# A change to a kernel

A Trainium2 kernel in raw Bass. Each change is traced through the code before it is run; then its result is given, and at the end why.

## The inputs

From the reference program:

~~~python
D_MODEL = 1024
BATCH = 1
SEQ = 512
DEPTH = 2
GRID_W = 64
CTX_LEN = 256
HEAD_DIM = 64
MIX_WIDTH = D_MODEL
ATT_WIDTH = MIX_WIDTH // 2
RET_WIDTH = MIX_WIDTH // 4
FOURIER_WIDTH = MIX_WIDTH - ATT_WIDTH - RET_WIDTH
ATT_Q_HEADS = ATT_WIDTH // HEAD_DIM
ATT_KV_HEADS = ATT_Q_HEADS // 4
ATT_GROUP = ATT_Q_HEADS // ATT_KV_HEADS
KV_WIDTH = ATT_KV_HEADS * HEAD_DIM
WINDOW = 128
BLOCK = 128
RET_HEADS = RET_WIDTH // HEAD_DIM
RET_CHUNK = 128
FOURIER_GROUPS = 4
FOURIER_DIM = FOURIER_WIDTH // FOURIER_GROUPS
PROJ_SIZES = (ATT_WIDTH, KV_WIDTH, KV_WIDTH, RET_WIDTH, RET_WIDTH, RET_WIDTH, RET_WIDTH, RET_WIDTH, FOURIER_WIDTH)
PROJ_WIDTH = ATT_WIDTH + 2 * KV_WIDTH + 5 * RET_WIDTH + FOURIER_WIDTH
D_FF = 4 * D_MODEL
N_MOD = 6
ROPE_BASE = 10000.0
EPS = 1e-6
NEG_INF = -1e30
kernel_name = 'hybrid_parallel_heads_dit_block'
_drawn_inputs = setup_inputs
def setup_inputs(seed: int = 0) -> dict:
    key = jax.random.key(seed)
    ks = jax.random.split(key, 20)
    f32 = jnp.float32
    def nrm(k, shape, scale):
        return jax.random.normal(k, shape, f32) * scale
    base_logit = jnp.asarray(np.log(2.0 ** (5 + np.arange(RET_HEADS)) - 1.0), f32)
    return {
        'x': nrm(ks[0], (BATCH, SEQ, D_MODEL), 1.0),
        'c': nrm(ks[1], (BATCH, D_MODEL), 1.0),
        'ctx': nrm(ks[2], (BATCH, CTX_LEN, D_MODEL), 1.0),
        'c_ctx': nrm(ks[3], (D_MODEL,), 1.0),
        'w_mod': nrm(ks[4], (DEPTH, D_MODEL, N_MOD * D_MODEL), 0.5 * D_MODEL ** -0.5),
        'b_mod': nrm(ks[5], (DEPTH, N_MOD * D_MODEL), 0.01),
        'norm1_g': 1.0 + nrm(ks[6], (DEPTH, D_MODEL), 0.01),
        'norm2_g': 1.0 + nrm(ks[7], (DEPTH, D_MODEL), 0.01),
        'w_in': nrm(ks[8], (DEPTH, D_MODEL, PROJ_WIDTH), D_MODEL ** -0.5),
        'w_out': nrm(ks[9], (DEPTH, MIX_WIDTH, D_MODEL), MIX_WIDTH ** -0.5),
        'q_norm_g': 1.0 + nrm(ks[10], (DEPTH, HEAD_DIM), 0.01),
        'k_norm_g': 1.0 + nrm(ks[11], (DEPTH, HEAD_DIM), 0.01),
        'attn_sink': nrm(ks[12], (DEPTH, ATT_Q_HEADS), 0.5),
        'ret_decay_logit': base_logit[None, None, :] + nrm(ks[13], (DEPTH, 2, RET_HEADS), 0.1),
        'ret_gn_g': 1.0 + nrm(ks[14], (DEPTH, RET_WIDTH), 0.01),
        'fourier_w': nrm(ks[15], (DEPTH, FOURIER_GROUPS, FOURIER_DIM, FOURIER_DIM), FOURIER_DIM ** -0.5),
        'w_ff1': nrm(ks[16], (DEPTH, D_MODEL, D_FF), D_MODEL ** -0.5),
        'w_ff2': nrm(ks[17], (DEPTH, D_FF, D_MODEL), D_FF ** -0.5),
    }
def setup_inputs(seed=0):
    import zlib
    import numpy as np
    out = dict(_drawn_inputs(seed))
    spreads = {}
    factors = {'norm1_g': 8.0,
     'norm2_g': 8.0,
     'q_norm_g': 8.0,
     'k_norm_g': 8.0,
     'attn_sink': 8.0,
     'ret_gn_g': 8.0}
    for name, (base, spread) in spreads.items():
        noise = np.random.default_rng([zlib.crc32(name.encode()), seed]).standard_normal(out[name].shape)
        drawn = base * np.exp(spread * noise) if base else spread * noise
        out[name] = jnp.asarray(drawn.astype(out[name].dtype))
    for name, factor in factors.items():
        out[name] = (out[name] * factor).astype(out[name].dtype)
    return out
~~~

## The kernel

This version passes the check below. Parts that the changes do not touch are left out, as marked.

~~~python
import concourse.bass as bass
from concourse import mybir
from contextlib import ExitStack
P = 128
D, DEPTH, LAT, CTX = 1024, 2, 512, 256
KT = D // P
NT, NL = (LAT + CTX) // P, LAT // P
# ... lines 8 to 13 stand in the diff
NCHUNK = DFF // P // CHUNK
UE = 1024
UP, UO, UF = 18, 8, 64
TAIL = 12
BASE = [0, UP + UO + UF + TAIL]
UNITS = 2 * (UP + UO + UF) + TAIL
NMOD = 48
MCH = 512
NST = 5
NSA = 4
# ... lines 24 to 27 left out
T_TMP = T_ROPE + NL * 256
# ... lines 29 to 31 left out
TABLE = T_MASK + 2 * 5 * P
def proj_tiles(layer):
    out = []
    for g, (_, n) in enumerate(GROUPS):
# ... lines 36 to 40 left out
def build(nc, a):
# ... lines 42 to 44 left out
    def sb(name, shape, dt=fp32):
        return stack.enter_context(nc.sbuf_tensor(name, shape, dt))
# ... lines 47 to 55 left out
    (rs,), (Ahi, Alo) = overlay(
        [("ret_scratch", [P, 24, 512], fp32)],
        [("Ahi", [P, KT, COLS], f32r), ("Alo", [P, KT, COLS], f32r)])
    (Xin, rows, modst), (Zc,), (Pb, PTs, AO, klk, modat, matt, kh), (Hhi, Hlo, tmpt), (Shi, Slo), (Pq, Pk, Pr, Pg, Pu) = overlay(
        [("Xin", [P, NT, D], fp32), ("rows", [P, 2, P], fp32),
         ("modst", [P, NST, UE], fp32)],
        [("Zc", [P, 2, 2, CTX], fp32)],
        [("Pb", [P, 2, 640], fp32), ("PTs", [P, 2, 640], fp32), ("AO", [P, 512], fp32), ("klk", [P, NT, 512], f32r),
         ("modat", [P, NSA, UE], fp32), ("matt", [P, 2, 2, MCH], fp32), ("kh", [P, 2, COLS], f32r)],
# ... lines 65 to 68 left out
    PG = [Pq, Pk, Pr, Pg, Pu]
# ... lines 70 to 77 left out
    (qs,), (W3,), (modraw,) = overlay([("qs", [P, 2, 2, 4, P], f32r)], [("W3", [P, 2, UE], f32r)], [("modraw", [P, 2, UE], fp32)])
# ... lines 79 to 89 left out
    ropeg = sb("ropeg", [P, NL, 4, HD])
    decay = sb("decay", [P, 2, 4, P])
    WCS = sb("WCS", [P, 2, 2, P])
    bmodT = sb("bmodT", [P, DEPTH, NMOD])
    parT = sb("parT", [P, 52])
    csil = sb("csil", [P, KT, 2])
    modT = sb("modT", [P, DEPTH, NMOD, 2])
    gs = sb("gs", [P, DEPTH, 2, KT, 2])
    qkg = sb("qkg", [P, 2, HD])
    sinkb = sb("sinkb", [P, DEPTH, 8])
    nsink = sb("nsink", [P, DEPTH, 8])
    dlog = sb("dlog", [P, DEPTH, 8])
    lgt = sb("lgt", [P, 4, 16])
    XQ = sb("XQ", [P, 2, 2, P])
    SD = sb("SD", [P, 2, NT, 2, P])
    lgp = sb("lgp", [P, 2, 2])
    ZE = sb("ZE", [P, 2, 4])
    CD = sb("CD", [P, 2, 2])
    fw = tmpt[:, TMP_W:TMP_W + 2 * HD].rearrange("p (q d) -> p q d", q=2)
    ssq = sb("ssq", [P, NT, 10])
    srt = sb("srt", [P, NT, 10])
    nm = sb("nm", [P, 2, 8])
    den = sb("den", [P, 2, 8])
    esi = sb("esi", [P, 8])
    es = sb("es", [P, 8])
# ... lines 115 to 121 stand in the diff
    psA, psB, psS = pb("psA", 1024), pb("psB", 1024), pb("psS", 1024)
# ... lines 123 to 135 stand in the diff
    modat_in = [stack.enter_context(nc.semaphore(f"modat_in{i}")) for i in range(NSA)]
    modst_in = [stack.enter_context(nc.semaphore(f"modst_in{i}")) for i in range(NST)]
    evac_index, n = {}, 0
    for l in range(DEPTH):
        for g, t, _ in proj_tiles(l):
            n += 2 if g == 2 else 1
            evac_index[l, g, t] = n
    TT = [NT, NL]
    CW = [COLS, LAT]
    LATENT, CONTEXT, BOTH = (0, LAT), (LAT, COLS), (0, COLS)
    NORMS = [(0, 0, BOTH), (0, 1, LATENT), (0, 1, CONTEXT), (1, 0, LATENT), (1, 0, CONTEXT), (1, 1, LATENT)]
    WIDE_LOW = (3, 4)
    LIN = [0, 128]
    LIN_FF = [16, LIN[1] + 8]
    RES = [0, 88]
    RES_FF = [16, RES[1] + 8]
    HID = [0, 36]
    MOD0 = 16
    MOD1 = 53
    DFT_FIRST = [28, 101]
    MID = 33
    LATE = 41
# ... lines 158 to 178 left out
    def zs_at(s):
        r0 = s * KT * COLS + 6 * COLS
        return rs[:, :, :].rearrange("p a b -> p (a b)")[:, r0:r0 + 2 * COLS].rearrange("p (c n) -> p c n", c=2)[:, :, 0:LAT]
    def kz_at(e):
        return rs[:, e // 2, (e % 2) * 256:(e % 2) * 256 + 256]
    def cent_at(t):
        return rs[:, t % 3, :]
    def sq_at(t):
        return rs[:, 3 + t % 2, :]
    def sum_at(t):
        return rs[:, 5, (t % 2) * 256:(t % 2) * 256 + 256]
    def xq_at(t):
        return rs[:, 12 + t % 2, :]
    def md_at(t, d):
        return rs[:, 14 + 2 * (t % 2) + d, :]
    def kv_at(e):
# ... lines 195 to 209 stand in the diff
        return klk[:, 3 * g:3 * g + 3, 256:512]
    NST_E = 2 * (NT - 1)
    Q_TR = [TR_FIRST[l] + TT[l] + 3 for l in range(DEPTH)]
    def norm_at(j):
        return (Tb, Ab)[j // 2 % 2][:, j % 2, :]
    OUT_PARTS = ((0, 3), (3, 6), (6, 7), (7, 8))
    out_banks = [psS[:, 0:512], psS[:, 512:1024], ps6[:, :], ps7[:, :]]
    sq_sums = Ab[:, 0, :]
    sq_flat = sqb[:, :, :].rearrange("p a b -> p (a b)")
# ... lines 219 to 223 left out
    TAIL0 = UP + UO + 64
    THIRD = BASE[1] + UP + UO + 2
# ... lines 226 to 274 left out
    def _(sp):
        def w_load(u, slot, dst, src, first):
            if not first:
                sp.wait_ge(S["lo_done"], (slot_before(u) if isinstance(u, int) else u - 2) + 1)
            sp.dma_start(dst, src).then_inc(raw_in[slot], 16)
        def m_load(w, slot, dst, src):
            if not isinstance(w, int) or w > MOD0 + 1:
                sp.wait_ge(S["mod_used"], w - 1 - MOD0)
            sp.dma_start(dst, src).then_inc(mod_in[slot], 16)
# ... lines 284 to 289 left out
        def proj_src(l, u):
            g, part = u // 4, u % 4
# ... lines 292 to 299 left out
        def tmp_load(l):
            for i, nme in enumerate(("q_norm_g", "k_norm_g")):
                sp.dma_start(qkg[:, i, :], a[nme][l].partition_broadcast(P)).then_inc(S["tmp_in"], 16)
            sp.dma_start(tmpt[:, 0:TMP_W], a["table"][:, T_TMP:T_MASK]).then_inc(S["tmp_in"], 16)
            for pp in range(2):
                sp.dma_start(fw[:, pp, :], a["fourier_w"][l, 2 * pp:2 * pp + 2].rearrange("g c d -> (g c) d"))\
                    .then_inc(S["tmp_in"], 16)
        con = S["consts_in"]
        sp.dma_start(ident[:, :], a["table"][:, T_ID:T_ID + P]).then_inc(con, 16)
        sp.dma_start(rows[0:96, 0, :], a["b_mod"].rearrange("l (t p) -> (l t) p", p=P)).then_inc(con, 16)
        for i, nme in enumerate(("norm1_g", "norm2_g")):
            sp.dma_start(rows[16 * i:16 * i + 16, 1, :], a[nme].rearrange("l (t p) -> (l t) p", p=P)).then_inc(con, 16)
        sp.dma_start(rows[32:40, 1, :], a["c"].rearrange("o (t p) -> (o t) p", p=P)).then_inc(con, 16)
        sp.dma_start(rows[40:48, 1, :], a["c_ctx"].rearrange("(t p) -> t p", p=P)).then_inc(con, 16)
        sp.dma_start(rows[48:52, 1, :], a["ret_gn_g"].rearrange("l (t p) -> (l t) p", p=P)).then_inc(con, 16)
        def first_mod(i):
            if i >= NST:
                before = i - NST
                sp.wait_ge(S[("mod_first", "mod_pe")[before % 2]], before // 2 + 1)
            w = 8 * (1 - i % 2) + i // 2
            sp.dma_start(modst[:, i % NST, :].rearrange("p (k n) -> p k n", k=2), mod_src(0, w // 4, w % 4)).then_inc(modst_in[i % NST], 16)
        def x_load(half, sem):
            for t in range(NT):
                rows_ = a["x"][0, t * P:(t + 1) * P] if t < NL else a["ctx"][0, (t - NL) * P:(t - NL + 1) * P]
                sp.dma_start(Xin[:, t, half * 512:half * 512 + 512], rows_[:, half * 512:half * 512 + 512]).then_inc(S[sem], 16)
# ... lines 325 to 332 left out
        late_ = S["late_in"]
        sp.dma_start(rope[:, :, :, :].rearrange("p a b c -> p (a b c)"), a["table"][:, T_ROPE:T_TMP]).then_inc(late_, 16)
        sp.dma_start(sinkb[:, :, :], a["attn_sink"].partition_broadcast(P)).then_inc(late_, 16)
        sp.dma_start(dlog[:, :, :], a["ret_decay_logit"].rearrange("l a h -> l (a h)").partition_broadcast(P)).then_inc(late_, 16)
        tmp_load(0)
        def beside(w):
            m_load(w, w % 2, m2(w % 2), mod_src(0, w // 4, w % 4))
        def amid(i):
            if i == 0:
                sp.wait_ge(S["g_cent"], NT)
            if i >= NSA:
                sp.wait_ge(S["mod_used"], MID + i - NSA + 1 - MOD0)
            sp.dma_start(modat[:, i % NSA, :].rearrange("p (k n) -> p k n", k=2), mod_src(0, 7 + i // 4, i % 4)).then_inc(modat_in[i % NSA], 16)
        def late(i):
            w = LATE + i
            m_load(w, w % 2, m2(w % 2), mod_src(0, 9 + i // 4, i % 4))
        for l in range(DEPTH):
            u0 = BASE[l]
            for u in range(UP):
                dst = (r2 if u < 16 else r4)((u0 + u) % 2)
                if u0 + u >= 2:
                    w_load(u0 + u, (u0 + u) % 2, dst, proj_src(l, u), False)
                if l == 0 and 4 <= u < 16:
                    beside(12 + u)
            wo = a["w_out"][l].rearrange("(k p) n -> p k n", p=P)
# ... lines 358 to 372 stand in the diff
                    sp.wait_ge(S["sc_ready"], l * NT + TT[l])
                    for i in (0, 1):
                        sp.dma_start(masks[:, i, :], a["table"][:, T_MASK + i * 5 * P:T_MASK + (i + 1) * 5 * P]).then_inc(S[("mask_even", "mask_odd")[i]], 16)
                if l and u == 3:
                    w_load(THIRD, 2, raws[2].rearrange("p (k n) -> p k n", k=8), ff1_src(l, 2), False)
                w_load(u0 + UP + u, (u0 + UP + u) % 2, r8((u0 + UP + u) % 2), wo[:, :, u * P:(u + 1) * P], False)
                if l == 0 and u == 3:
                    for i in range(8):
                        amid(i)
                    sp.wait_ge(S["lin_ready"], 1)
# ... lines 383 to 387 left out
            uf = u0 + UP + UO
# ... lines 389 to 408 left out
            if l == 0:
                sp.wait_ge(S["lin_ready"], UO)
# ... lines 411 to 420 left out
            for i, (w, c, k) in enumerate(last):
                u = uf + 60 + i
                x = raws[slot_of(u)]
                if u == TAIL0:
                    sp.wait_ge(S["mod_evac"], 24)
# ... lines 426 to 429 left out
        for m0, m1 in OUT_PARTS:
            sp.wait_ge(S["out_a"], m1)
            sp.dma_start(a["out"][0].rearrange("(t p) d -> p t d", p=P)[:, :, m0 * P:m1 * P], outs[:, :, m0 * P:m1 * P]).then_inc(S["stored"], 16)
        sp.wait_ge(S["stored"], 16 * len(OUT_PARTS))
    @blk.gpsimd
    def _(pool):
        nc.gpsimd.memset(WCS[:, :, :, :], 0.0).then_inc(S["pool_init"], 1)
        nc.gpsimd.memset(ones[:, :], 1.0).then_inc(S["pool_init"], 1)
        nc.gpsimd.memset(epst[:, :], EPS).then_inc(S["pool_init"], 1)
        nc.gpsimd.memset(SD[:, :, :, :, :], 0.0).then_inc(S["sd_zero"], 1)
        def low_parts(u0, u1):
            with pool.Fori(u0 // 2, u1 // 2) as i:
                for s in range(2):
                    pool.wait_ge(S["hi_done"], i * 2 + s + 1)
                    nc.gpsimd.tensor_tensor(Wlo[:, s, :], raw[:, s, :], Whi[:, s, :], ALU.subtract).then_inc(S["lo_done"], 1)
        def low_part(u):
            pool.wait_ge(S["hi_done"], u + 1)
            nc.gpsimd.tensor_tensor(Wlo[:, u % 2, :], raw[:, u % 2, :], Whi[:, u % 2, :], ALU.subtract).then_inc(S["lo_done"], 1)
        steps = [0, 0]
        def rotate(v, t, ready, out_sem):
            pool.wait_ge(S["p_ready"], ready)
# ... lines 451 to 454 left out
            nc.gpsimd.tensor_tensor(h4(tmp[:, 0:256]), h4(v), c.unsqueeze(1).to_broadcast([P, 4, HD]), ALU.mult).then_inc(S["rot_step"], 1)
            for f in range(2):
                nc.gpsimd.tensor_tensor(halves(tmp[:, 256:512])[:, :, f, :], halves(v)[:, :, 1 - f, :],
                                        sn[:, f, :].unsqueeze(1).to_broadcast([P, 4, HD // 2]), ALU.mult).then_inc(S["rot_step"], 1)
            steps[0] += 3
            pool.wait_ge(S["rot_step"], steps[0])
            nc.gpsimd.tensor_tensor(v, tmp[:, 0:256], tmp[:, 256:512], ALU.add).then_inc(out_sem, 1)
        def norm(n):
            c0, c1 = NORMS[n][2]
            for j in range(1, KT, 2):
                pool.wait_ge(S["a_hi"], 8 * n + j + 1)
                nc.gpsimd.tensor_tensor(Alo[:, j, c0:c1], norm_at(j)[:, c0:c1], Ahi[:, j, c0:c1], ALU.subtract).then_inc(S["a_lo_odd"], 1)
        def mid(i):
            src, acc, part, wd, w = modat[:, i % NSA, :], matt[:, i // 4], i % 4, 20 + i, MID + i - MOD0
            pool.wait_ge(modat_in[i % NSA], 16 * (i // NSA + 1))
            if i:
                pool.wait_ge(S["mod_used"], w)
# ... lines 472 to 474 left out
            nc.gpsimd.tensor_tensor(acc if part == 0 else macc[:, :, :], x[0], col[0], ALU.mult).then_inc(S["mid_step"], 1)
            pool.wait_ge(S["mid_step"], steps[1])
            if part:
                steps[1] += 1
                nc.gpsimd.tensor_tensor(acc, acc, macc[:, :, :], ALU.add).then_inc(S["mid_step"], 1)
                pool.wait_ge(S["mid_step"], steps[1])
            nc.gpsimd.tensor_tensor(macc[:, :, :], x[1], col[1], ALU.mult).then_inc(S["mod_step"], 3)
            pool.wait_ge(S["mod_step"], wd * 3 + 3)
            nc.gpsimd.tensor_tensor(acc, acc, macc[:, :, :], ALU.add).then_inc(S["mod_used"], 1)
        def low_stash(i):
            if i == 0:
                pool.wait_ge(S["mod_used"], MID + 8 - MOD0)
            if i == NSA:
                pool.wait_ge(S["modp_ready"], 7)
            u = UP + 2 + i
            pool.wait_ge(S["hi_done"], u + 1)
            nc.gpsimd.tensor_tensor(Slo[:, i, :], raw[:, u % 2, :], Shi[:, i, :], ALU.subtract).then_inc(S["lo_done"], 1)
        low_parts(0, 2)
        for l in range(DEPTH):
            if l == 0:
                norm(0)
                low_parts(2, 10)
                pool.wait_ge(S["late_in"], 48)
                for i in range(8):
# ... lines 499 to 501 left out
                    rotate(Pk[:, i % 4, 256:512] if i < 4 else Pr[:, i % 4, 0:256], i % 4, evac_index[0, 1 if i < 4 else 2, i % 4],
                           S["rq_ready" if i < 4 else "rk_ready"])
                low_parts(18, UP + 2)
            else:
                low_parts(BASE[1] + 2, BASE[1] + UP + 2)
            pool.wait_ge(S["prep_act"], 15 * (l + 1))
            pool.wait_ge(S["unit_done"], UP * (l + 1))
            for j in range(NT - 1):
                for d in range(2):
# ... lines 511 to 514 left out
                    else:
                        pool.wait_ge(S["p_ready"], evac_index[l, 2, t])
                    nc.gpsimd.tensor_tensor(kz_at(e).rearrange("p (h d) -> p h d", h=4), Pr[:, t, 0:256].rearrange("p (h d) -> p h d", h=4),
                                            ZE[:, d, :].unsqueeze(2).to_broadcast([P, 4, HD]), ALU.mult).then_inc(S["kz_ready"], 1)
            def decayed_queries(t):
                if t >= 2:
                    pool.wait_ge(S["ret_ready"], l * NT + t - 1)
                for d in range(2):
                    nc.gpsimd.tensor_tensor(xq_at(t).rearrange("p (d q n) -> p d q n", d=2, q=2)[:, d], rqT[:, :, t * P:(t + 1) * P],
                                            XQ[:, d, :, :], ALU.mult).then_inc(S["xq_ready"], 1)
# ... lines 525 to 530 stand in the diff
            for g in range(2):
                if g:
                    pool.wait_ge(S["kl_ready"], 2 * l + 1)
                pool.wait_ge(S["kq_hi"], 4 * l + 2 * g + 2)
                q = slice(64 * g, 64 * g + 64)
                nc.gpsimd.tensor_tensor(kl_at(g)[q], thirds(kT[q, :]), thirds(kh[q, g, :]), ALU.subtract).then_inc(S["kl_ready"], 1)
            pool.wait_ge(S["kl_ready"], 2 * l + 2)
            for t in range(TT[l]):
                if t + 2 < TT[l]:
# ... lines 540 to 544 left out
                nc.gpsimd.tensor_tensor(c3, c3, gst[:, t % 3, 3, :].unsqueeze(2).to_broadcast([P, 8, HD]), ALU.mult).then_inc(S["g_gate"], 1)
# ... lines 546 to 548 left out
                nc.gpsimd.tensor_tensor(sum_at(t), cent_at(t)[:, 0:256], cent_at(t)[:, 256:512], ALU.add).then_inc(S["ro_ready"], 1)
            uf = BASE[l] + UP + UO
            if l == 0:
# ... lines 552 to 562 left out
                for u in range(uf + 60, BASE[1] + 2):
                    pool.wait_ge(S["hi_done"], u + 1)
                    i = slot_of(u)
                    nc.gpsimd.tensor_tensor(wlos[i], raws[i], whis[i], ALU.subtract).then_inc(S["lo_done"], 1)
            else:
                low_parts(uf - UO + 2, uf - UO + 4)
                pool.wait_ge(S["third_hi"], 1)
                nc.gpsimd.tensor_tensor(wlos[2], raws[2], whis[2], ALU.subtract).then_inc(S["third_lo"], 1)
                low_parts(uf - UO + 4, uf + 2)
                pool.wait_ge(S["hi_done"], THIRD + 1)
                nc.gpsimd.memset(spare[:, 0:1], 0.0).then_inc(S["lo_done"], 1)
# ... lines 574 to 577 left out
    def _(act):
        def hi(slot, round_, sem, value):
# ... lines 580 to 582 left out
            nc.scalar.activation(whis[slot], raws[slot], ACT.Copy).then_inc(S["hi_done"], 1)
        def hi_static(u):
            if u < UNITS:
                sem, value = unit_through(slot_before(u)) if u >= 2 else (None, 0)
                if u == TAIL0:
                    sem, value = "mod_used", MOD1 + 48 - MOD0
# ... lines 589 to 594 left out
        def hi_stash(i):
# ... lines 596 to 600 left out
            nc.scalar.activation(Shi[:, i, :], raw[:, u % 2, :], ACT.Copy).then_inc(S["hi_done"], 1)
# ... lines 602 to 609 left out
        def norm_root(n):
            t0, t1 = NORMS[n][2][0] // P, NORMS[n][2][1] // P
# ... lines 612 to 657 left out
        def row_copy(c):
            act.wait_ge(S["mod_pe"], 4 * c + 4)
            if c:
                act.wait_ge(S["row_turned"], c)
            nc.scalar.activation(mod_row, psS[0:2, 512 * c:512 * c + 512], ACT.Copy).then_inc(S["row_copied"], 1)
# ... lines 663 to 678 left out
        for l in range(DEPTH):
# ... lines 680 to 684 left out
            for u in range(UP):
                last_of_group = (u % 4 == 3) if u < 16 else (u == 17)
                if last_of_group:
# ... lines 688 to 690 left out
                    for j, (gg, t, w) in enumerate(tiles):
# ... lines 692 to 695 left out
                        dst, src = PG[g][:, t, 0:w], tokbank[t][:, 0:w]
                        if g == 0:
                            dst = dst.rearrange("p (j a d) -> p a j d", j=4, a=2)
                            src = src.rearrange("p (a j d) -> p a j d", a=2, j=4)
                        if g == 2:
                            nc.scalar.activation(dst[:, 0:256], src[:, 0:256], ACT.Copy, scale=HD ** -0.5).then_inc(S["p_ready"], 1)
                            nc.scalar.activation(dst[:, 256:512], src[:, 256:512], ACT.Copy).then_inc(S["p_ready"], 1)
                        else:
                            nc.scalar.activation(dst, src, ACT.Silu if g == 3 else ACT.Copy).then_inc(S["p_ready"], 1)
# ... lines 705 to 720 left out
            for j, (kind, i) in enumerate(trs[l]):
                act.wait_ge(S["tr_ready"], TR_FIRST[l] + j + 1)
                src = turn_bank(j)
                if kind == "q":
                    dst, src = qT[:, :, i * P:(i + 1) * P], src[:, 0:512].rearrange("p (a b) -> p a b", a=4)
                elif kind == "k":
                    dst, src = kT[:, :], src[:, 0:COLS]
                else:
                    dst, src = (rqT if kind == "rq" else rkT)[:, i, 0:CW[l]], src[:, 0:CW[l]]
                nc.scalar.activation(dst, src, ACT.Copy).then_inc(S["tr_evac"], 1)
            def key_hi(g):
                for half_ in range(2):
                    nc.scalar.activation(kh[64 * half_:64 * half_ + 64, g, :], kT[64 * g:64 * g + 64, :], ACT.Copy).then_inc(S["kq_hi"], 1)
            act.wait_ge(S["mod_used"], DFT_FIRST[l] + NL - 1 - MOD0)
            key_hi(0)
            act.wait_ge(S["mod_used"], DFT_FIRST[l] + NL - MOD0)
            za = psA[:, :].rearrange("p (a b) -> p a b", a=2)
            nc.scalar.activation(zs_at(0)[:, :, 0:FL], za[:, :, 0:FL], ACT.Copy)
# ... lines 739 to 748 stand in the diff
                    act.wait_ge(S["s_ready"], ITEM_FIRST[l] + 8 * (b - 1))
                for g in range(2):
                    q = slice(64 * g, 64 * g + 64)
                    nc.scalar.activation(qs[q, b % 2, g, :, :], qT[q, :, b * P:(b + 1) * P], ACT.Copy).then_inc(S["qb_hi"], 1)
            n_items = 8 * TT[l]
            if l == 0:
                act.wait_ge(S["y_ready"], 1)
                nc.scalar.activation(Ahi[:, 6:8, LAT:COLS], psB[:, 0:512].rearrange("p (a b) -> p a b", a=2), ACT.Copy).then_inc(S["y_hi"], 1)
            query_hi(0)
            def y_high(c):
                act.wait_ge(S["y_ready"], 2 * l + 2 + c)
                nc.scalar.activation(Ahi[:, 6 + c, 0:LAT], psS[:, c * 512:c * 512 + 512], ACT.Copy).then_inc(S["y_hi"], 1)
            def retention(s):
                if 1 <= s < TT[l] + 1:
# ... lines 763 to 766 left out
                    nc.scalar.activation(sq_at(t), psS[:, (t % 2) * 512:(t % 2) * 512 + 512], ACT.Square, scale=HD ** -0.5).then_inc(S["g_sq"], 1)
# ... lines 768 to 775 left out
            def attention(s):
                if 2 <= s < n_items + 2:
# ... lines 778 to 782 left out
                    nc.scalar.activation(PTs[:, it % 2, 0:w], psS[:, 0:w], ACT.Copy).then_inc(S["pt_evac"], 1)
                if s < n_items:
# ... lines 785 to 791 left out
                    nc.scalar.activation(Pb[:, it % 2, 0:w], pair[it % 2][:, 0:w], ACT.Exp, bias=nm[:, q, h:h + 1],
                                         scale=-1.0, accum_out=den[:, q, h:h + 1]).then_inc(S["s_exp"], 1)
# ... lines 794 to 798 left out
                if s >= 12 and (s - 12) % 8 == 0 and (s - 12) // 8 < TT[l]:
                    b = (s - 12) // 8
                    act.wait_ge(S["aoT_ready"], l * NT + b + 1)
                    nc.scalar.activation(Ahi[:, 0:4, b * P:(b + 1) * P], (ps6, ps7)[b % 2][:, :].rearrange("p (a b) -> p a b", a=4), ACT.Copy).then_inc(S["aoT_hi"], 1)
# ... lines 803 to 812 left out
            def relu(f, hpar, p, k, value, span, at=0, later=False):
                c0, c1 = span
                act.wait_ge(S["lin_ready"], value)
                nc.scalar.activation(Tb[:, k % 2, c0:c1], pair[p][:, at + c0:at + c1], ACT.Relu).then_inc(S["relu_done"], 1)
                if not later:
                    hidden_hi(f, hpar, k, span)
            def hidden_hi(f, hpar, k, span):
                c0, c1 = span
                act.wait_ge(S["h_full"], f + 1)
                nc.scalar.activation(Hhi[:, hpar, k, c0:c1], Ab[:, k % 2, c0:c1], ACT.Copy).then_inc(S["h_hi"], 1)
            first, lin, hid = (0, CW[l]) if l else LATENT, LIN_FF[l], HID[l]
# ... lines 824 to 910 left out
    def _(dve):
        V = nc.vector
# ... lines 913 to 957 left out
        def gain(l, k, t0=0, t1=KT):
# ... lines 959 to 961 left out
        def norm_root(n):
            t0, t1 = NORMS[n][2][0] // P, NORMS[n][2][1] // P
# ... lines 964 to 1004 left out
        def prep_gains(l):
# ... lines 1006 to 1017 left out
            for s in range(2):
                src = lgt[64 * s:64 * s + 64, 3, 0:8].rearrange("p (d q s) -> p d q s", d=2, s=2)
# ... lines 1020 to 1033 left out
        link(V.tensor_copy(bmodT[:, :, :].rearrange("p a b -> p (a b)"), ps7[:, 0:96]), "par_ready")
        link(V.tensor_copy(parT[:, :], ps7[:, 96:148]), "par_ready")
# ... lines 1036 to 1074 left out
        for l in range(DEPTH):
# ... lines 1076 to 1078 left out
            def rotate(v, nh, C, Sn, r, out_sem):
# ... lines 1080 to 1088 left out
                link(V.tensor_tensor(v, scr[:, 1, 0:n], scr[:, 2, 0:n], ALU.add), out_sem)
            def q_squares(t):
                if t < TT[l]:
                    dve.wait_ge(S["p_ready"], evac_index[l, 0, t])
# ... lines 1093 to 1096 left out
            def k_squares():
                for t in range(NT):
                    dve.wait_ge(S["p_ready"], evac_index[l, 1, t])
# ... lines 1100 to 1105 left out
            def qk(t):
                for v, nh, c0, i, sem in ((Pq[:, t, :], 8, 0, 0, "q_ready"), (Pk[:, t, 0:P], 2, 8, 1, "k_ready")):
# ... lines 1108 to 1113 left out
                    else:
                        link(V.tensor_tensor(v3, v3, bc(qkg[:, i, :], 1, [P, nh, HD]), ALU.mult), sem)
            def rq(t):
                rotate(Pk[:, t, 256:512], 4, rope[:, t, 2, :], rope[:, t, 3, :], 1, "rq_ready")
            def rk(t):
                dve.wait_ge(S["p_ready"], evac_index[l, 2, t])
                rotate(Pr[:, t, 0:256], 4, rope[:, t, 2, :], rope[:, t, 3, :], 1, "rk_ready")
            def centre(t):
                v = Pr[:, t, 256:512].rearrange("p (h d) -> p h d", h=4)
                dve.wait_ge(S["p_ready"], evac_index[l, 2, t])
# ... lines 1124 to 1134 left out
            for u in range(2, UP):
                if l == 0:
# ... lines 1137 to 1140 left out
                    for w in ((14 + u,) if u < 14 else ()):
                        dve.wait_ge(mod_in[w % 2], 16 * mod_loads(w))
                        mod_unit(S["mod_used"], w - MOD0, w - 8, w % 4, modraw[:, w % 2, :], maccs[w // 4 % 2])
                for f, *args in work.get(u, []):
                    f(*args)
            def states(e0, e1):
                for e in range(e0, e1):
                    j, d = e // 2, e % 2
                    if e >= 2:
                        dve.wait_ge(S["st_ready"], l * NST_E * 4 + 4 * (e - 1))
                    dve.wait_ge(S["kv_ready"], l * (NT - 1) + j + 1)
                    kv = kv_at(e)
                    for s in range(2):
                        for q in range(2):
                            rows_, cols_ = slice(64 * s, 64 * s + 64), slice(64 * s, 64 * s + 64)
# ... lines 1156 to 1168 stand in the diff
            def y_context():
                dve.wait_ge(S["y_hi"], 1)
                V.tensor_tensor(Alo[:, 6:8, LAT:COLS], psB[:, 0:512].rearrange("p (a b) -> p a b", a=2), Ahi[:, 6:8, LAT:COLS], ALU.subtract).then_inc(S["y_lo"], 1)
            def query_lo(b, g):
                dve.wait_ge(S["qb_hi"], 2 * (l * NT + b) + g + 1)
                q, across = slice(64 * g, 64 * g + 64), slice(64 - 64 * g, 128 - 64 * g)
                V.tensor_tensor(qs[across, b % 2, g, :, :], qT[q, :, b * P:(b + 1) * P], qs[q, b % 2, g, :, :], ALU.subtract).then_inc(S["qb_lo"], 1)
            n_items = 8 * TT[l]
            def retention(s):
                if l == 0 and s == 0:
                    y_context()
                if s < TT[l]:
# ... lines 1181 to 1184 left out
                    for d in range(2):
                        V.tensor_tensor(md_at(t, d).rearrange("p (s n) -> p s n", s=2), pair[t % 2][:, :].rearrange("p (s n) -> p s n", s=2)[:, :, 0:256],
                                        decay[:, d, :, :].rearrange("p (s q) n -> p s (q n)", s=2), ALU.mult).then_inc(S["md_ready"], 1)
                if s < 2:
                    query_lo(0, s)
                if 1 <= s < TT[l] + 1:
# ... lines 1191 to 1193 left out
                    dve.wait_ge(S["p_ready"], evac_index[l, 3, t])
                    if t >= 3:
                        dve.wait_ge(S["ro_ready"], r - 2)
                    V.tensor_tensor(cent_at(t), psS[:, (t % 2) * 512:(t % 2) * 512 + 512], Pg[:, t, :], ALU.mult).then_inc(S["g_cent"], 1)
# ... lines 1198 to 1210 left out
            def attention(s):
# ... lines 1212 to 1216 left out
                if s >= 11 and (s - 11) % 8 == 0 and (s - 11) // 8 < TT[l]:
                    b = (s - 11) // 8
                    dve.wait_ge(S["pv_ready"], ITEM_FIRST[l] + 8 * b + 8)
                    V.tensor_tensor(AO[:, :].rearrange("p (h d) -> p h d", h=8), (ps6, ps7)[b % 2][:, :].rearrange("p (h d) -> p h d", h=8),
                                    bc(es[:, :], 2, [P, 8, HD]), ALU.mult).then_inc(S["ao_ready"], 1)
                if s < n_items:
# ... lines 1223 to 1226 left out
                    if k == 0 and b < 2:
                        dve.wait_ge(S[("mask_even", "mask_odd")[b]], 16 * (l + 1))
# ... lines 1229 to 1377 left out
    def _(pe):
        mm = nc.tensor.matmul
# ... lines 1380 to 1432 left out
        def first_mod(i):
            c, part, slot = i // 4, i % 4, (2 * i + 1) % NST
# ... lines 1435 to 1467 left out
        for l in range(DEPTH):
# ... lines 1469 to 1472 left out
            for u in range(UP):
# ... lines 1474 to 1476 left out
                part = u % 4
# ... lines 1478 to 1481 left out
                for t, w in here:
                    if l == 0 and u == 0 and t == NL:
                        pe.wait_ge(S["mod_evac"], 4)
# ... lines 1485 to 1488 left out
                    if part == 0 and g > 0:
                        prev = max(gg for gg, tt, _ in tiles if tt == t and gg < g) if any(tt == t and gg < g for gg, tt, _ in tiles) else None
                        if prev is not None:
                            pe.wait_ge(S["p_ready"], evac_index[l, prev, t])
                    for kk in range(nk):
# ... lines 1494 to 1504 left out
                        first, fin = part == 0 and kk == 0, part == parts - 1 and kk == nk - 1
# ... lines 1506 to 1509 left out
                    if t == here[-1][0]:
                        last.then_inc(S["unit_done"], 1)
# ... lines 1512 to 1517 left out
                for c in ([u // 4 + 3] if l == 0 and u in (7, 11, 15) else []):
                    pe.wait_ge(S["prep_wd"], 2)
                    pe.wait_ge(S["mod_evac"], c)
                    mod_sums(S["mod_used"], 4 * c + 3 - MOD0, 4 * c - 5, maccs[c % 2])
            pe.wait_ge(S["p_ready"], max(v for (ll, _, _), v in evac_index.items() if ll == l))
            tb = [[0, 0, 0, 0], [NT, NT, NL, NL]][l]
            for j, (kind, i) in enumerate(trs[l]):
# ... lines 1525 to 1535 left out
                else:
                    pe.wait_ge(S["rq_ready"], tb[2] + NL)
                    pe.wait_ge(S["rk_ready"], tb[3] + NL)
                    for t in range(TT[l]):
                        src = Pk[:, t, 256 + i * P:256 + (i + 1) * P] if kind == "rq" else Pr[:, t, i * P:(i + 1) * P]
                        last = tr(dst[:, t * P:(t + 1) * P], src)
                last.then_inc(S["tr_ready"], 1)
            def key_values(e0, e1):
                for e in range(e0, e1):
# ... lines 1545 to 1548 left out
                    if e == 4:
                        pe.wait_ge(S["tr_evac"], TR_FIRST[l] + 9)
                    if e >= 8:
                        pe.wait_ge(S["st_ready"], 4 * (l * NST_E + 2 * (e // 2 - 4) + 2))
                    for q in range(2):
                        last = mm(kv_at(e)[:, q * P:(q + 1) * P], kz_at(e)[:, q * P:(q + 1) * P], Pr[:, t, 256 + q * P:256 + (q + 1) * P], start=True, stop=True)
                    if e % 2:
                        last.then_inc(S["kv_ready"], 1)
            if l == 0:
# ... lines 1558 to 1585 stand in the diff
                for c in range(2):
                    for s in range(2):
                        last = mm(psB[:, c * 256:(c + 1) * 256], WCS[:, s, c, :], Zc[:, s, c, :], start=(s == 0), stop=(s == 1))
                last.then_inc(S["y_ready"], 1)
            def fourier_out(c):
                pe.wait_ge(S["g_cent"], l * NT + TT[l] - 1 + c)
                for s in range(2):
                    last = mm(psS[:, c * 512:c * 512 + 512], WCS[:, s, c, :], zs_at(s)[:, c], start=(s == 0), stop=(s == 1))
                last.then_inc(S["y_ready"], 1)
            n_items = 8 * TT[l]
            def retention(s):
                if s < TT[l]:
# ... lines 1598 to 1603 left out
                    for h in range(4):
                        q = slice(64 * (h % 2), 64 * (h % 2) + 64)
                        c0 = 512 * (h % 2) + P * (h // 2)
                        last = mm(pair[t % 2][:, c0:c0 + P], rkT[q, h // 2, tc], rqT[q, h // 2, tc], start=True, stop=True)
# ... lines 1608 to 1617 left out
                if s < TT[l]:
                    t, r = s, l * NT + s
                    if t == 0:
                        pe.wait_ge(S["st_ready"], (l + 1) * 4 * NST_E)
# ... lines 1622 to 1701 left out
            def tile(dst, weights, offs, hi_, lo_, span, opens=True, closes=True):
                for c0, c1, _ in reversed(columns_of(span)):
                    for i, off in enumerate(offs):
                        wh, wl = weights[0][:, off:off + P], weights[1][:, off:off + P]
                        first, fin = opens and i == 0, closes and i == len(offs) - 1
# ... lines 1707 to 1824 left out
            if l == 0:
# ... lines 1826 to 1842 left out
                for k in range(4):
                    uu = uf + 64 + k
                    pe.wait_ge(S["lo_done"], uu + 1)
                    for o in range(2):
# ... lines 1847 to 1850 left out
                        tile(pair[o], slots(uu), offs[o], Hhi[:, 1], Hlo[:, 1], LATENT).then_inc(S["lin_ready"], 1)
# ... lines 1852 to 1869 left out
            else:
# ... lines 1871 to 1874 left out
                for k in range(4):
                    uu = uf + 60 + k
                    pe.wait_ge(S["lo_done"], uu + 1)
                    for o in range(2):
# ... lines 1879 to 1883 left out
                        tile(pair[m % 2], slots(uu), offs, Hhi[:, 1], Hlo[:, 1], LATENT).then_inc(S["lin_ready"], 1)
# ... lines 1885 to 1888 left out
def tables():
# ... lines 1890 to 1892 left out
    tab = np.zeros((P, TABLE), f)
    tab[:, T_ID:T_ID + P] = np.eye(P)
    q, k = i[:, None], i[None, :]
    before, after = np.where(k >= q, 0.0, -1e30), np.where(k <= q, 0.0, -1e30)
    for at, mask in ((1, after), (4, before), (5, before), (9, after)):
        tab[:, T_MASK + at * P:T_MASK + (at + 1) * P] = mask
    tok = np.arange(LAT)
    def cs(pos, half):
        fr = (f(10000.0) ** (-np.arange(half, dtype=f) / f(half))).astype(f)
        ang = (pos.astype(f)[:, None] * fr[None, :]).astype(f).astype(np.float64)
        return np.cos(ang), np.sin(ang)
# ... lines 1904 to 1906 left out
    rope = np.stack([np.concatenate([rc, rc, cc, cc], 1), np.concatenate([-rsn, rsn, -csn, csn], 1),
                     np.concatenate([tc, tc], 1), np.concatenate([-tsn, tsn], 1)], 1)
    tab[:, T_ROPE:T_TMP] = rope.reshape(NL, P, 4 * HD).transpose(1, 0, 2).reshape(P, -1)
    t0 = tab[:, T_TMP:]
    kq = i[None, :] - i[:, None]
    t0[:, TMP_DPOS:TMP_DPOS + P] = np.maximum(kq, 0)
    t0[:, TMP_DNEG:TMP_DNEG + P] = np.maximum(-kq, 0)
    t0[:, TMP_MPOS:TMP_MPOS + P] = kq >= 0
    t0[:, TMP_MNEG:TMP_MNEG + P] = kq <= 0
    j = np.arange(HD)
    ang = 2 * np.pi * (np.outer(j, j) % HD) / HD
    for s, m in enumerate((np.cos(ang), -np.sin(ang))):
        for b in range(2):
            t0[b * HD:(b + 1) * HD, TMP_C + s * P + b * HD:TMP_C + s * P + (b + 1) * HD] = m
    t0[:, TMP_IDX:TMP_IDX + 2] = np.stack([P - 1 - i, i], 1)
    t0[:, TMP_XI:TMP_XI + 2 * P] = np.concatenate([i + 1, P - i])[None]
    def dft(n):
# ... lines 1924 to 1931 stand in the diff
def kernel(**inputs):
    import numpy as _np
    import concourse.bacc as _bacc
    from concourse import mybir as _mybir
    from concourse.bass_utils import run_bass_kernel_spmd as _run
    nc = _bacc.Bacc("TRN2", target_bir_lowering=False, num_devices=1, dynamic_dma_scratch_size=1024)
    arrays, args = {}, {}
    consts = tables()
    for name in _INS + list(consts):
# ... lines 1941 to 1943 left out
    args["out"] = nc.dram_tensor("out_0_dram", (1, LAT, D), _mybir.dt.float32, kind="ExternalOutput").ap()
# ... lines 1945 to 1947 left out
~~~

## The check

Each version is built for the chip and then run in the instruction-level simulator with its race detector on. The run must end, and the outputs must be finite and agree with the reference within bounds. A version can fail by a data race, a semaphore race, a deadlock, NaN or inf, wrong values, a read of memory that it has not written, or a refusal by the build. The simulator fills memory that was never written with NaN and refuses most reads of bytes that still belong to an earlier tile. The race detector takes semaphore waits and drains, with what follows from them, as order. Queue order serves between TensorE's matmuls and transposes, except in the row-tile case below; on another engine it does not order a compute instruction's write after an earlier compute instruction's read, whatever the distance. It also counts as data races, when nothing orders them, two engines on one PSUM bank and 32-partition quadrant, reads included; two matmuls from different row tiles of one tiling mode into one bank and quadrant; and two Pool instructions in which different Q7 cores both read or both write the same 16 partitions, the cores being counted from each operand's start partition. A wait on an engine's compute instruction covers its earlier compute instructions. Most reads of SBUF or PSUM bytes last written under another tensor's name are refused, padding included.

## Change 1, to the kernel above

~~~diff
--- before.py
+++ after.py
@@ -8,6 +8,7 @@
 COLS = LAT + CTX
 HD = 64
 FL, FC = LAT // 2 + 1, CTX // 2 + 1
+LAT_W, CTX_W = 6 * P, 2 * P
 GROUPS = [(0, 512), (512, 512), (1024, 512), (1536, 512), (2048, 256)]
 DFF = 4096
 CHUNK = 4
@@ -115,7 +116,6 @@
     gst = sb("gst", [P, 3, 4, 8])
     vm = sb("vm", [P, NT, 4])
     epst = sb("epst", [P, 1])
-    dft3 = sb("dft3", [P, 2 * FL])
     spare = sb("spare", [P, 2])
     def pb(name, n):
         return stack.enter_context(nc.psum_tensor(name, [P, n], fp32))
@@ -123,13 +123,13 @@
     pair = [psA, psB]
     ps6, ps7 = pb("ps6", 512), pb("ps7", 512)
     tokbank = [psA[:, 0:512], psA[:, 512:1024], psB[:, 0:512], psB[:, 512:1024], psS[:, 0:512], psS[:, 512:1024]]
-    names = """consts_in late_in xa_in xb_in third_hi third_lo mid_step dft_in row_copied row_turned tmp_in stored rows_T par_ready csil_ready mod_pe mod_first mod_used mod_step modp_ready mod_red mod_evac xT_ready x_ready
+    names = """consts_in late_in xa_in xb_in third_hi third_lo mid_step row_copied row_turned tmp_in stored rows_T par_ready csil_ready mod_pe mod_first mod_used mod_step modp_ready mod_red mod_evac xT_ready x_ready
         stat_sq stat_done sq_sum rt_sqrt rstd_ready rb_ready dve a_full a_hi a_lo_even a_lo_odd hi_done lo_done unit_done proj_ready p_ready qk_var qk_sqrt
         q_ready k_ready rq_ready rk_ready tr_ready tr_evac za_evac zb_evac zc_evac y_ready y_hi y_lo
         kz_ready kv_ready st_ready sc_ready md_ready sd_zero xq_ready rot_step ret_ready g_cent g_sq g_gate g_var g_sqrt g_inv v_sum v_ready ro_ready rT_ready rT_hi rT_lo
         kq_hi kl_ready kl_zero qb_hi qb_lo s_ready s_max s_exp pt_ready pt_evac pv_ready es_in es_out ao_ready aoT_ready aoT_hi aoT_lo
         lin_ready relu_done h_full h_hi h_lo resid_done prep_lg prep_e prep_act prep_w prep_wd prep_dm out_T out_a
-        act pool_init mask_even mask_odd""".split()
+        act fold_half fold_ready zs_zero pool_init mask_even mask_odd""".split()
     S = {n: stack.enter_context(nc.semaphore(n)) for n in names}
     raw_in = [stack.enter_context(nc.semaphore(f"raw_in{i}")) for i in range(3)]
     mod_in = [stack.enter_context(nc.semaphore(f"mod_in{i}")) for i in range(2)]
@@ -195,15 +195,13 @@
         bank = (ps6[:, :], ps7[:, :], psS[:, 0:512], psS[:, 512:1024])[e // 2 % 4]
         return bank[:, (e % 2) * 256:(e % 2) * 256 + 256]
     def mod_loads(w):
-        return (w - MOD0) // 2 + 1 - ((4 if w % 2 else 5) if w >= LATE else 0)
-    def dft_home(l, k):
-        return dft3[:, :] if k == 2 else modraw[:, (DFT_FIRST[l] + k % 3) % 2, :]
-    def dft_wait(engine, l, k):
-        w = DFT_FIRST[l] + k % 3
-        if k == 2:
-            engine.wait_ge(S["dft_in"], 16 * (l + 1))
-        else:
-            engine.wait_ge(mod_in[w % 2], 16 * (mod_loads(w) + k // 3))
+        return (w - MOD0) // 2 + 1 - ((5 if w % 2 else 6) if w >= LATE else 0)
+    def dft_home(w, n):
+        return modraw[:, w % 2, 0:n]
+    def fold(i):
+        return rs[:, 18 + i // 2, (i % 2) * 256:(i % 2) * 256 + 256]
+    def fold_half(i):
+        return rs[:, 6 + i, 0:256]
     def thirds(x):
         return x.rearrange("p (a n) -> p a n", a=3)
     def kl_at(g):
@@ -358,15 +356,9 @@
             for u in range(2):
                 w_load(u0 + UP + u, (u0 + UP + u) % 2, r8((u0 + UP + u) % 2), wo[:, :, u * P:(u + 1) * P], False)
             w = DFT_FIRST[l]
-            for k in range(2):
-                m_load(w + k, (w + k) % 2, dft_home(l, k)[:, 0:2 * FL], a["dft_lat"][k])
-            if l:
-                sp.wait_ge(S["mod_used"], DFT_FIRST[0] + 3 - MOD0)
-            sp.dma_start(dft3[:, :], a["dft_lat"][2]).then_inc(S["dft_in"], 16)
-            for k in range(3, NL + (l == 0)):
-                sp.wait_ge(S["mod_used"], w + k - 3 + 1 - MOD0)
-                src = a["dft_lat"][k] if k < NL else a["dft_ctx"]
-                sp.dma_start(dft_home(l, k)[:, 0:2 * FL if k < NL else 4 * FC], src).then_inc(mod_in[(w + k % 3) % 2], 16)
+            m_load(w, w % 2, dft_home(w, LAT_W), a["dft_lat"])
+            if l == 0:
+                m_load(w + 1, (w + 1) % 2, dft_home(w + 1, CTX_W), a["dft_ctx"])
             for u in range(2, UO):
                 if u == 3:
                     sp.wait_ge(S["xq_ready"], 2 * (l * NT + TT[l]))
@@ -525,6 +517,11 @@
             pool.wait_ge(S["tr_evac"], Q_TR[l])
             decayed_queries(0)
             decayed_queries(1)
+            nc.gpsimd.memset(zs_at(1)[:, :, 0:FL:FL - 1], 0.0).then_inc(S["zs_zero"], 1)
+            if l == 0:
+                nc.gpsimd.memset(Zc[:, 1, :, 0:FC:P], 0.0).then_inc(S["zs_zero"], 1)
+            else:
+                nc.gpsimd.memset(spare[:, 0:1], 0.0).then_inc(S["zs_zero"], 1)
             pool.wait_ge(S["tr_evac"], TR_FIRST[l] + len(trs[l]))
             nc.gpsimd.memset(klk[:, :, 256:512].bitcast(fp32), 0.0).then_inc(S["kl_zero"], 1)
             pool.wait_ge(S["kl_zero"], l + 1)
@@ -739,10 +736,11 @@
             nc.scalar.activation(zs_at(0)[:, :, FL:LAT], za[:, :, LAT - FL:0:-1], ACT.Copy).then_inc(S["za_evac"], 1)
             if l == 0:
                 act.wait_ge(S["mod_used"], DFT_FIRST[0] + NL + 1 - MOD0)
-                for s in range(2):
-                    zc = psS[:, s * 512:(s + 1) * 512].rearrange("p (a b) -> p a b", a=2)
-                    nc.scalar.activation(Zc[:, s, :, 0:FC], zc[:, :, 0:FC], ACT.Copy)
-                    nc.scalar.activation(Zc[:, s, :, FC:CTX], zc[:, :, CTX - FC:0:-1], ACT.Copy, scale=1.0 - 2 * s).then_inc(S["zc_evac"], 1)
+                zc = psS[:, 0:512].rearrange("p (a b) -> p a b", a=2)
+                nc.scalar.activation(Zc[:, 0, :, 0:FC], zc[:, :, 0:FC], ACT.Copy)
+                nc.scalar.activation(Zc[:, 0, :, FC:CTX], zc[:, :, CTX - FC:0:-1], ACT.Copy).then_inc(S["zc_evac"], 1)
+                nc.scalar.activation(Zc[:, 1, :, 1:P], zc[:, :, FC:CTX], ACT.Copy)
+                nc.scalar.activation(Zc[:, 1, :, FC:CTX], zc[:, :, CTX - 1:P:-1], ACT.Copy, scale=-1.0).then_inc(S["zc_evac"], 1)
             key_hi(1)
             def query_hi(b):
                 if b >= 2:
@@ -1156,13 +1154,29 @@
                             V.scalar_tensor_tensor(out=SD[rows_, d, j + 1, q, cols_], in0=SD[rows_, d, j, q, cols_], scalar=CD[rows_, d, q:q + 1],
                                                    in1=kv[rows_, q * P + 64 * s:q * P + 64 * s + 64], op0=ALU.mult, op1=ALU.add)\
                                 .then_inc(S["st_ready"], 1)
+            def folds():
+                dve.wait_ge(S["unit_done"], UP * (l + 1))
+                dve.wait_ge(S["p_ready"], evac_index[l, 4, NL - 1])
+                x = [Pu[:, t, :] for t in range(NT)]
+                V.tensor_tensor(fold_half(0), x[0], x[2], ALU.add).then_inc(S["fold_half"], 1)
+                V.tensor_tensor(fold_half(1), x[1], x[3], ALU.add).then_inc(S["fold_half"], 1)
+                V.tensor_tensor(fold(2), x[0], x[2], ALU.subtract).then_inc(S["fold_ready"], 1)
+                V.tensor_tensor(fold(3), x[1], x[3], ALU.subtract).then_inc(S["fold_ready"], 1)
+                dve.wait_ge(S["fold_half"], 2 * l + 2)
+                V.tensor_tensor(fold(0), fold_half(0), fold_half(1), ALU.add).then_inc(S["fold_ready"], 1)
+                V.tensor_tensor(fold(1), fold_half(0), fold_half(1), ALU.subtract).then_inc(S["fold_ready"], 1)
+                if l == 0:
+                    dve.wait_ge(S["p_ready"], evac_index[0, 4, NT - 1])
+                    V.tensor_tensor(fold(4), x[4], x[5], ALU.add).then_inc(S["fold_ready"], 1)
+                    V.tensor_tensor(fold(5), x[4], x[5], ALU.subtract).then_inc(S["fold_ready"], 1)
+            folds()
             dve.wait_ge(S["sd_zero"], 1)
             dve.wait_ge(S["prep_act"], 15 * (l + 1))
             states(0, NST_E)
             dve.wait_ge(S["mod_used"], DFT_FIRST[l] + NL - MOD0)
-            zb = psB[:, :].rearrange("p (a b) -> p a b", a=2)
-            V.tensor_copy(zs_at(1)[:, :, 0:FL], zb[:, :, 0:FL])
-            V.tensor_scalar(zs_at(1)[:, :, FL:LAT], zb[:, :, LAT - FL:0:-1], -1.0, None, ALU.mult).then_inc(S["zb_evac"], 1)
+            zb = psA[:, :].rearrange("p (a b) -> p a b", a=2)
+            V.tensor_copy(zs_at(1)[:, :, 1:FL - 1], zb[:, :, FL:LAT])
+            V.tensor_scalar(zs_at(1)[:, :, FL:LAT], zb[:, :, LAT - 1:FL - 1:-1], -1.0, None, ALU.mult).then_inc(S["zb_evac"], 1)
             def y_low(c):
                 dve.wait_ge(S["y_hi"], 2 * l + 2 + c)
                 V.tensor_tensor(Alo[:, 6 + c, 0:LAT], psS[:, c * 512:c * 512 + 512], Ahi[:, 6 + c, 0:LAT], ALU.subtract).then_inc(S["y_lo"], 1)
@@ -1558,28 +1572,28 @@
                 pe.wait_ge(S["mod_evac"], 7)
             key_values(0, 8)
             pe.wait_ge(S["tr_evac"], TR_FIRST[l] + len(trs[l]))
-            for k in range(NL):
-                if k == NL - 1:
+            w = DFT_FIRST[l]
+            pe.wait_ge(mod_in[w % 2], 16 * mod_loads(w))
+            pe.wait_ge(S["fold_ready"], (0, 6)[l] + 4)
+            lat_tab = dft_home(w, LAT_W)
+            for k, (first, step, t0, n) in enumerate(((0, 4, 0, P), (2, 4, P, P), (1, 2, 2 * P, 2 * P), (1, 2, 4 * P, 2 * P))):
+                if k == 2:
                     key_values(8, NST_E)
-                dft_wait(pe, l, k)
-                tab = dft_home(l, k)
-                for s in range(2):
+                for c in range(2):
+                    last = mm(psA[:, c * 512 + first:c * 512 + 512:step], fold(k)[:, c * P:(c + 1) * P], lat_tab[:, t0:t0 + n], start=(k < 3), stop=(k != 2))
+                last.then_inc(S["mod_used"], 1)
+            if l == 0:
+                pe.wait_ge(mod_in[(w + 1) % 2], 16 * mod_loads(w + 1))
+                pe.wait_ge(S["fold_ready"], 6)
+                pe.wait_ge(S["st_ready"], 4 * 8)
+                ctx_tab = dft_home(w + 1, CTX_W)
+                for k in range(2):
                     for c in range(2):
-                        last = mm(pair[s][:, c * 512:c * 512 + FL], Pu[:, k, c * P:(c + 1) * P], tab[:, s * FL:(s + 1) * FL],
-                                  start=(k == 0), stop=(k == NL - 1))
-                last.then_inc(S["mod_used"], 1)
-            if l == 0:
-                dft_wait(pe, 0, NL)
-                pe.wait_ge(S["st_ready"], 4 * 8)
-                tab = dft_home(0, NL)[:, 0:4 * FC].rearrange("p (s k n) -> p s k n", s=2, k=2)
-                for s in range(2):
-                    for c in range(2):
-                        for k in range(2):
-                            last = mm(psS[:, s * 512 + c * 256:s * 512 + c * 256 + FC], Pu[:, NL + k, c * P:(c + 1) * P], tab[:, s, k, :],
-                                      start=(k == 0), stop=(k == 1))
+                        last = mm(psS[:, c * 256 + k:c * 256 + 256:2], fold(4 + k)[:, c * P:(c + 1) * P], ctx_tab[:, k * P:(k + 1) * P], start=True, stop=True)
                 last.then_inc(S["mod_used"], 1)
             pe.wait_ge(S["za_evac"], l + 1)
             pe.wait_ge(S["zb_evac"], l + 1)
+            pe.wait_ge(S["zs_zero"], 2 * l + 2)
             pe.wait_ge(S["prep_wd"], 2 * l + 2)
             if l == 0:
                 pe.wait_ge(S["zc_evac"], 2)
@@ -1924,8 +1938,12 @@
         w = 2 * np.pi * (np.outer(np.arange(n), np.arange(n)) % n) / n
         w = w[:, :n // 2 + 1]
         return (np.stack([np.cos(w), np.sin(w)]) / np.sqrt(n * HD)).astype(f)
-    lat = dft(LAT).reshape(2, NL, P, FL).transpose(1, 2, 0, 3).reshape(NL, P, 2 * FL)
-    ctx = dft(CTX).reshape(2, 2, P, FC).transpose(2, 0, 1, 3).reshape(P, 4 * FC)
+    (lc, ls), (xc, xs) = [[part[0:P] for part in dft(n)] for n in (LAT, CTX)]
+    odd = np.arange(1, LAT // 2, 2)
+    turn = np.where(odd % 4 == 1, f(1), f(-1))
+    lat = np.concatenate([lc[:, 0::4], ls[:, 4:FL - 1:4], lc[:, 2::4], ls[:, 2::4], lc[:, odd], ls[:, odd],
+                          -turn * ls[:, odd], turn * lc[:, odd]], 1).astype(f)
+    ctx = np.concatenate([xc[:, 0::2], xs[:, 2:FC - 1:2], xc[:, 1::2], xs[:, 1::2]], 1).astype(f)
     return {"table": tab, "dft_lat": np.ascontiguousarray(lat), "dft_ctx": np.ascontiguousarray(ctx)}
 _INS = ["x", "c", "ctx", "c_ctx", "w_mod", "b_mod", "norm1_g", "norm2_g", "w_in", "w_out", "q_norm_g", "k_norm_g",
         "attn_sink", "ret_decay_logit", "ret_gn_g", "fourier_w", "w_ff1", "w_ff2"]
~~~

### Trace

1. The hunks, in order.
 - `LAT_W, CTX_W = 6 * P, 2 * P`: widths 768 and 256.
 - `dft3` is removed (514 fp32 a partition).
 - Semaphores: `dft_in` goes; `fold_half`, `fold_ready`, `zs_zero` come.
 - `mod_loads` subtracts 5 or 6; `dft_home` is now in `modraw`; `fold` takes rows 18 to 20 of `rs`, `fold_half` rows 6 and 7.
 - sync: one lat load per layer, one ctx load in layer 0.
 - Pool: memsets of two `zs_at(1)` columns and two `Zc` columns, or `spare`.
 - ACT: `Zc` is evacuated from `psS[:, 0:512]` only.
 - DVE: `folds()` is added; `zb` now views `psA` instead of `psB`.
 - PE: four strided DFT steps into `psA`, two into `psS`, and a wait on `zs_zero`.
 - `tables()`: new column orders.

2. Table widths. `lc` has 257 columns. `lc[:, 0::4]` gives 65 and `ls[:, 4:256:4]` gives 63, together 128. `lc[:, 2::4]` and `ls[:, 2::4]` give 64 + 64. The odd parts give 128 + 128, twice. The total is 768 = `LAT_W`, under the 1024 of a `modraw` slot. For ctx, 65 + 63 + 64 + 64 = 256 = `CTX_W`. Both fit.

3. Do the strides place them well? k=0 writes columns 0, 4, ..., 508: cosine j lands at j up to 256, then sine 4 at 260, so sine j is at 256 + j. k=1 puts sine 2 at 258. k=2 and 3 put cosine 1..255 on the odd columns and sine 1 at 257. DVE reads `zb[:, :, FL:LAT]`, columns 257..511, into 1..255, and 511 down to 257 into 257..511: 255 elements each. ctx: sine j is at 128 + j; ACT reads 129..255 and 255 down to 129, 127 elements each. The places agree.

4. Algebra. Tiles differ by 128 of 512, a phase of j·π/2. For j mod 4 = 0 the sum of all four is `fold(0)`; for 2, x0 - x1 + x2 - x3 is `fold(1)`. For odd j, x0 - x2 takes cos and sin, and x1 - x3 takes -turn·sin and turn·cos, as built. ctx uses x4 + x5 and x4 - x5. The values are right.

5. Accumulation bits: does a second `start` spoil the first? The Trainium skill's PSUM page says that a first matmul clears the bits of its whole bank and quadrants, not the data. k=0 and k=1 are complete alone. k=2 starts on the odd columns and k=3 adds with start=False, with only `key_values(8, NST_E)` ahead of k=2, in ps6. Nothing clears between k=2 and k=3. Sound.

6. `mod_loads`. Odd slot: w = 17, 19, ..., 29 are 7 loads, and w=41 gives (25)//2 + 1 - 5 = 8. Even: 16..28 are 7, and w=42 gives 14 - 6 = 8. In layer 1, w=101 gives 43 - 5 = 38, one fewer than before, matching the dropped k=4 load. `mod_used` still rises by 5 in layer 0 and by 4 in layer 1. These close.

7. `rs` rows. `kz_at` uses 0..4, `fold_half` 6 and 7, `zs_at(0)` 9..11, `xq_at` 12..13, `md_at` 14..17, `fold` 18..20, `zs_at(1)` 21..23. They are disjoint. Rows 6, 7 and 18..20 lie over `Ahi[:, 4:6]` and `Alo[:, 4:6]`, whose projection reads end at `dve.wait_ge(S["unit_done"], UP * (l + 1))`. `fold(0)` waits for `fold_half` 2l + 2. PE waits for `fold_ready` 4, then 6, and 10 in layer 1, which match the increments.

8. Does `Pu` lose a guard? By the printed shapes `kh` falls on `Pu`, if `Pu` is 256 wide. `key_hi(0)` waits for the third DFT step, and PE took `fold_ready` >= 4 before it, so tiles 0..3 have been read. `key_hi(1)` in layer 0 follows the ctx steps, behind `fold_ready` 6. Ordered.

9. Pool memset of `Zc` over `Pq`: it waits for `Q_TR[0]` = `TR_FIRST` + 9. The order in `trs` is left out; the count TT + 3 fits the q, k and rq transposes. The printed lines show no fault. `zs_zero` reaches 2l + 2 before PE reads on. Columns 0 and 256 are disjoint from the DVE copies. The `spare` memset of layer 1 is far from the later one, with `hi_done` between.

10. PSUM evacuation of the DFT. ACT runs `act.wait_ge(S["mod_used"], DFT_FIRST[l] + NL - MOD0)`, then `za = psA[:, :].rearrange(...)` and two copies out of it, the second with `za_evac`. DVE runs `dve.wait_ge(S["mod_used"], DFT_FIRST[l] + NL - MOD0)`, then `zb = psA[:, :].rearrange(...)`, a `tensor_copy` and a `tensor_scalar` with `zb_evac`. In layer 0 both wait for 28 + 4 - 16 = 16. ACT touches columns 0..256 of each bank, DVE columns 257..511, with both c, so both engines read both `psA` banks on all four quadrants.

11. Does anything order the two? DVE has no wait on `za_evac`: between `states(0, NST_E)` and `V.tensor_copy` only the `mod_used` wait stands. ACT has no wait on `zb_evac` between `key_hi(0)` and its two copies; `key_hi` has none either. `za_evac` and `zb_evac` are awaited here by PE alone, afterwards. Could `states` order them? Its waits (`st_ready`, `kv_ready`) predate the release and say nothing of ACT's copies. Before the change ACT read `psA` and DVE read `psB`, so the same waits sufficed. The Trainium skill's PSUM page says that a ScalarE read with a VectorE read on one bank and quadrant raises a collision, even on disjoint columns.

12. Remaining place: ACT's `Zc` copies read `psS` bank 0. DVE's last `psS` reads are e = 4 and 5 there, before `st_ready` 32, which PE awaits before its ctx writes. That one is ordered.

13. Weighing. Arithmetic, counts and rows hold. The fault is the pair of unordered evacuations of `psA`, present in both layers on every schedule, since one semaphore value releases both engines. The forecast is a PSUM bank conflict between ACT and DVE in layer 0, reported as a data race.

Verdict before the run: it fails with a data race (chance of passing: 4 in 100).

### Result

The version failed with a data race.

~~~text
PsumBankConflict: PSUM bank conflict (core 0): DVE READ(psA) and the earlier Activation READ(psA) both use PSUM bank 0, partitions 0-31, and nothing orders them: the earlier instruction is Activation instruction #133 and engine DVE is only synchronized with Activation instructions through #129.
Prior Instruction I-1379 : ACT Activation out=[dt.float32@ret_scratch_set+4865:[[12288, 128], [768, 2], [1, 255]]] in=[dt.float32@psA_set+255:[[1024, 128], [512, 2], [-1, 255]], 0, 1, 0] func=ActivationFunctionType.Copy  update:S[za_evac]++1
Current Instruction I-3646 : DVE TensorCopy wait:S[mod_used]>=16 out=[dt.float32@ret_scratch_set+10753:[[12288, 128], [768, 2], [1, 255]]] in=[dt.float32@psA_set+257:[[1024, 128], [512, 2], [1, 255]]] 
~~~

## Trying a fix

Steps 10 and 11 found it. Activation #133, I-1379, is the second `psA` copy, the one that updates `za_evac`; DVE's I-3646 is the `tensor_copy` from column 257, behind `mod_used` >= 16 only and synchronized through Activation #129. DVE must wait for `za_evac` in both layers; PE already waits for both.

~~~diff
--- before.py
+++ after.py
@@ -1175,4 +1175,5 @@
             states(0, NST_E)
             dve.wait_ge(S["mod_used"], DFT_FIRST[l] + NL - MOD0)
+            dve.wait_ge(S["za_evac"], l + 1)
             zb = psA[:, :].rearrange("p (a b) -> p a b", a=2)
             V.tensor_copy(zs_at(1)[:, :, 1:FL - 1], zb[:, :, FL:LAT])
~~~

`za_evac` rises once per layer, on ACT's second copy, so `l + 1` covers both ACT reads before DVE touches `psA`. No cycle shows: the third DFT step and ACT's copies need `states`, which DVE has finished, and neither needs `zb_evac`. PE's next `psA` writes still wait for both. The remaining risk is a fault that this early stop hid, such as the Pool memset of `Zc` over `Pq`, whose transpose order is left out. Chance of passing: 87 in 100.

The patched version passed the check.

The pass confirms that ordering DVE's reads behind ACT's removes the conflict and that nothing hidden stops the check; the patched version was not run on a chip. It cures the fault and gives up the overlap of the two evacuations. "DVE must wait for `za_evac`" is too strong: ACT could wait for `zb_evac` instead, or ACT could evacuate `psA[:, 0:512]` and DVE `psA[:, 512:1024]`, each with its own `c`.

## Why change 1 failed

The deciding rule is on the Trainium skill's PSUM page: two engines that access one bank and quadrant at the same time conflict, reads included; the check reports it where nothing orders the two. Before change 1 placement protected these lines: the sine results lay in `psB`, so DVE read other banks than ACT under the same waits. On a chip, reads that overlap in time raise `PSUM_COLLISION` and mostly return wrong data, by that page; not run.

The trace in hindsight. Steps 10 and 11 decided it, and they hold. The recount agrees on table widths 768 and 256, `mod_loads` 7, 8 and 38, `fold_ready` 4, 6 and 10, and the `rs` rows; offsets 4865 and 10753 are the expected 9 * 512 + 257 and 21 * 512 + 1. Step 8 assumes the width of `Pu` and step 9 the order in `trs`, both in left-out lines. The patched version passed with the folds, tables, counts and memsets unchanged, which settles those doubts for the check. The conflict in layer 1 follows from the same code, but the failing run stopped in layer 0 before reaching it.

To carry over. When a change packs results that two engines evacuate into one PSUM tensor, list the banks and quadrants each engine reads after the shared wait; unordered accesses to disjoint columns of one bank and quadrant still conflict, even read against read. Order such accesses, or give each engine its own banks or quadrants.
